# Expert loop of the MoE: semaphore signalling of the half-size block path on the tensor engine, and the split of its output evacuation between the scalar and vector engines

A Trainium2 kernel in raw Bass, reviewed for correctness before it was run.

## The reference

~~~python
import jax
import jax.numpy as jnp
from jax import lax
import numpy as np
D_MODEL = 1024
BATCH = 1
SEQ = 512
DEPTH = 1
GRID_W = 64
CTX_LEN = 256
RET_HEADS = 4
RET_W = D_MODEL // 2
RET_HEAD_DIM = RET_W // RET_HEADS
MLSTM_HEADS = 4
MLSTM_W = D_MODEL // 2
MLSTM_HEAD_DIM = MLSTM_W // MLSTM_HEADS
MIX_W = RET_W + MLSTM_W
GATE_COLS = 4 * MLSTM_HEADS
IN_COLS = 4 * RET_W + 4 * MLSTM_W + GATE_COLS
CONV_W = 3
CHUNK = 128
ROPE_BASE = 10000.0
N_EXPERTS = 64
TOP_K = 8
N_GROUPS = 8
TOPK_GROUPS = 4
EXPERT_FF = 256
SHARED_FF = 256
ROUTED_SCALE = 2.5
EXPERT_BLOCK = 128
N_MOD = 6
EPS = 1e-6
kernel_name = 'hybrid_retention_mlstm_moe_dit_block'
def rmsnorm(x, g):
    x32 = x.astype(jnp.float32)
    y = x32 * lax.rsqrt(jnp.mean(x32 * x32, axis=-1, keepdims=True) + EPS)
    return (y * g.astype(jnp.float32)).astype(x.dtype)
def modulate(h, shift, scale):
    return h * (1.0 + scale) + shift
def head_norm(t, gain):
    t32 = t.astype(jnp.float32)
    mu = jnp.mean(t32, axis=-1, keepdims=True)
    var = jnp.mean(jnp.square(t32 - mu), axis=-1, keepdims=True)
    y = (t32 - mu) * lax.rsqrt(var + EPS)
    B, H, N, Dh = t.shape
    return y.transpose(0, 2, 1, 3).reshape(B, N, H * Dh) * gain.astype(jnp.float32)
def split_heads(t, n_heads):
    B, N, W = t.shape
    return t.reshape(B, N, n_heads, W // n_heads).transpose(0, 2, 1, 3)
def flip_seq(t):
    return None if t is None else jnp.flip(t, axis=2)
def to_chunks(t):
    B, H, N = t.shape[:3]
    return jnp.moveaxis(t.reshape(B, H, N // CHUNK, CHUNK, *t.shape[3:]), 2, 0)
def from_chunks(t):
    t = jnp.moveaxis(t, 0, 2)
    B, H, nc, C = t.shape[:4]
    return t.reshape(B, H, nc * C, *t.shape[4:])
def rope_tables(rows, cols):
    quarter = RET_HEAD_DIM // 4
    freqs = ROPE_BASE ** (-jnp.arange(quarter, dtype=jnp.float32) / quarter)
    ang = jnp.concatenate([rows[:, None] * freqs, cols[:, None] * freqs], axis=-1)
    return jnp.cos(ang), jnp.sin(ang)
def rope_2d(t, cos, sin):
    half = t.shape[-1] // 2
    t1, t2 = t[..., :half], t[..., half:]
    cos = cos.astype(t.dtype)[None, None]
    sin = sin.astype(t.dtype)[None, None]
    return jnp.concatenate([t1 * cos - t2 * sin, t2 * cos + t1 * sin], axis=-1)
def conv3(t, w, b):
    tp = jnp.pad(t, ((0, 0), (1, 1), (0, 0)))
    return tp[:, :-2] * w[0] + tp[:, 1:-1] * w[1] + tp[:, 2:] * w[2] + b
def retention_scan(q, k, v, log_gamma, s0):
    idx = jnp.arange(CHUNK, dtype=jnp.float32)
    lg = log_gamma[:, None]
    k_decay = jnp.exp((CHUNK - 1 - idx) * lg)[None, :, :, None]
    q_decay = jnp.exp((idx + 1) * lg)[None, :, :, None]
    chunk_decay = jnp.exp(CHUNK * log_gamma)[None, :, None, None]
    rel = idx[:, None] - idx[None, :]
    intra = jnp.where(rel >= 0, jnp.exp(jnp.maximum(rel, 0.0) * lg[:, :, None]), 0.0)[None]
    xs = (to_chunks(k), to_chunks(v)) + (() if q is None else (to_chunks(q),))
    def step(S, blk):
        kb, vb = blk[0], blk[1]
        S_next = S * chunk_decay + jnp.einsum('bhcd,bhce->bhde', kb * k_decay, vb)
        if q is None:
            return S_next, None
        qb = blk[2]
        scores = jnp.einsum('bhid,bhjd->bhij', qb, kb) * intra
        out = (jnp.einsum('bhij,bhje->bhie', scores, vb)
               + jnp.einsum('bhid,bhde->bhie', qb * q_decay, S))
        return S_next, out
    s_fin, outs = lax.scan(step, s0, xs)
    return (None if q is None else from_chunks(outs)), s_fin
def mlstm_scan(q, k, v, i_pre, f_pre, state0):
    idx = jnp.arange(CHUNK)
    causal = (idx[:, None] >= idx[None, :])
    log_f = jax.nn.log_sigmoid(f_pre)
    xs = (to_chunks(k), to_chunks(v), to_chunks(i_pre), to_chunks(log_f)) + (
        () if q is None else (to_chunks(q),))
    def step(carry, blk):
        Cm, n, m = carry
        kb, vb, ib, lfb = blk[0], blk[1], blk[2], blk[3]
        b = jnp.cumsum(lfb, axis=-1)
        b_tot = b[..., -1]
        log_ws = b_tot[..., None] - b + ib
        m_next = jnp.maximum(b_tot + m, jnp.max(log_ws, axis=-1))
        decay_prev = jnp.exp(b_tot + m - m_next)
        ws = jnp.exp(log_ws - m_next[..., None])
        C_next = decay_prev[..., None, None] * Cm + jnp.einsum('bhcd,bhce->bhde', kb * ws[..., None], vb)
        n_next = decay_prev[..., None] * n + jnp.einsum('bhc,bhcd->bhd', ws, kb)
        if q is None:
            return (C_next, n_next, m_next), None
        qb = blk[4]
        log_w = jnp.where(causal, b[..., :, None] - b[..., None, :] + ib[..., None, :], -jnp.inf)
        log_inter = b + m[..., None]
        m_i = jnp.maximum(log_inter, jnp.max(log_w, axis=-1))
        w = jnp.exp(log_w - m_i[..., None])
        inter = jnp.exp(log_inter - m_i)
        scores = jnp.einsum('bhid,bhjd->bhij', qb, kb) * w
        num = (jnp.einsum('bhij,bhje->bhie', scores, vb)
               + inter[..., None] * jnp.einsum('bhid,bhde->bhie', qb, Cm))
        den = jnp.sum(scores, axis=-1) + inter * jnp.einsum('bhid,bhd->bhi', qb, n)
        h = num / jnp.maximum(jnp.abs(den), jnp.exp(-m_i))[..., None]
        return (C_next, n_next, m_next), h
    s_fin, outs = lax.scan(step, state0, xs)
    return (None if q is None else from_chunks(outs)), s_fin
def zero_states(B):
    r = jnp.zeros((B, RET_HEADS, RET_HEAD_DIM, RET_HEAD_DIM), jnp.float32)
    m = (jnp.zeros((B, MLSTM_HEADS, MLSTM_HEAD_DIM, MLSTM_HEAD_DIM), jnp.float32),
         jnp.zeros((B, MLSTM_HEADS, MLSTM_HEAD_DIM), jnp.float32),
         jnp.zeros((B, MLSTM_HEADS), jnp.float32))
    return (r, r, m, m)
def mixer_sublayer(h, rope, init, w_in, log_decay, ret_norm_g, conv_w, conv_b,
                   gate_b, mlstm_norm_g, w_out, with_output):
    B, N, _ = h.shape
    R, M = RET_W, MLSTM_W
    p = h @ w_in
    rq, rk, rv, rg = p[..., :R], p[..., R:2 * R], p[..., 2 * R:3 * R], p[..., 3 * R:4 * R]
    o0 = 4 * R
    mqk = jax.nn.silu(conv3(p[..., o0:o0 + 2 * M], conv_w, conv_b))
    mv = p[..., o0 + 2 * M:o0 + 3 * M]
    mo = p[..., o0 + 3 * M:o0 + 4 * M]
    gates = (p[..., o0 + 4 * M:].astype(jnp.float32) + gate_b.astype(jnp.float32).reshape(-1))
    gates = gates.reshape(B, N, 4, MLSTM_HEADS).transpose(2, 0, 3, 1)
    i_f, f_f, i_b, f_b = gates[0], gates[1], gates[2], gates[3]
    rq = split_heads(rq, RET_HEADS) * (RET_HEAD_DIM ** -0.5)
    rk = split_heads(rk, RET_HEADS)
    if rope is not None:
        rq = rope_2d(rq, *rope)
        rk = rope_2d(rk, *rope)
    rv = split_heads(rv, RET_HEADS)
    mq = split_heads(mqk[..., :M], MLSTM_HEADS)
    mk = split_heads(mqk[..., M:], MLSTM_HEADS) * (MLSTM_HEAD_DIM ** -0.5)
    mv = split_heads(mv, MLSTM_HEADS)
    log_gamma = -jnp.exp(log_decay.astype(jnp.float32))
    qr = rq if with_output else None
    qm = mq if with_output else None
    rs_f, rs_b, ms_f, ms_b = init
    ret_f, rs_f = retention_scan(qr, rk, rv, log_gamma[0], rs_f)
    ret_b, rs_b = retention_scan(flip_seq(qr), flip_seq(rk), flip_seq(rv), log_gamma[1], rs_b)
    ml_f, ms_f = mlstm_scan(qm, mk, mv, i_f, f_f, ms_f)
    ml_b, ms_b = mlstm_scan(flip_seq(qm), flip_seq(mk), flip_seq(mv), flip_seq(i_b), flip_seq(f_b), ms_b)
    states = (rs_f, rs_b, ms_f, ms_b)
    if not with_output:
        return None, states
    ret = head_norm(ret_f + flip_seq(ret_b), ret_norm_g) * jax.nn.silu(rg.astype(jnp.float32))
    mls = head_norm(ml_f + flip_seq(ml_b), mlstm_norm_g) * jax.nn.sigmoid(mo.astype(jnp.float32))
    y = jnp.concatenate([ret, mls], axis=-1).astype(h.dtype) @ w_out
    return y, states
def swiglu(t, wg, wu, wd):
    return (jax.nn.silu(t @ wg) * (t @ wu)) @ wd
def routed_experts(t, eidx, wts, w_gate, w_up, w_down):
    T, D = t.shape
    A = T * TOP_K
    e_flat = eidx.reshape(-1)
    tok_flat = jnp.repeat(jnp.arange(T, dtype=jnp.int32), TOP_K)
    w_flat = wts.reshape(-1)
    order = jnp.argsort(e_flat)
    e_s, tok_s, w_s = e_flat[order], tok_flat[order], w_flat[order]
    sizes = jnp.zeros((N_EXPERTS,), jnp.int32).at[e_flat].add(1)
    starts = jnp.cumsum(sizes) - sizes
    padded = (sizes + EXPERT_BLOCK - 1) // EXPERT_BLOCK * EXPERT_BLOCK
    pends = jnp.cumsum(padded)
    pstarts = pends - padded
    dest = pstarts[e_s] + (jnp.arange(A, dtype=jnp.int32) - starts[e_s])
    P = -(-(A + N_EXPERTS * (EXPERT_BLOCK - 1)) // EXPERT_BLOCK) * EXPERT_BLOCK
    NB = P // EXPERT_BLOCK
    buf_tok = jnp.zeros((P,), jnp.int32).at[dest].set(tok_s)
    buf_w = jnp.zeros((P,), t.dtype).at[dest].set(w_s)
    block_e = jnp.clip(jnp.searchsorted(pends, jnp.arange(NB, dtype=jnp.int32) * EXPERT_BLOCK,
                                        side='right'), 0, N_EXPERTS - 1)
    def body(y, blk):
        tok, wb, e = blk
        xb = t[tok]
        hb = jax.nn.silu(xb @ w_gate[e]) * (xb @ w_up[e])
        return y.at[tok].add((hb @ w_down[e]) * wb[:, None]), None
    y, _ = lax.scan(body, jnp.zeros_like(t),
                    (buf_tok.reshape(NB, EXPERT_BLOCK), buf_w.reshape(NB, EXPERT_BLOCK), block_e))
    return y
def moe_ffn(h, w_router, router_bias, w_gate, w_up, w_down, ws_gate, ws_up, ws_down):
    B, N, D = h.shape
    T = B * N
    t = h.reshape(T, D)
    scores = jax.nn.sigmoid((t @ w_router).astype(jnp.float32))
    sel = scores + router_bias.astype(jnp.float32)
    grp = lax.top_k(sel.reshape(T, N_GROUPS, N_EXPERTS // N_GROUPS), 2)[0].sum(-1)
    _, gidx = lax.top_k(grp, TOPK_GROUPS)
    gmask = jax.nn.one_hot(gidx, N_GROUPS, dtype=jnp.float32).sum(1) > 0
    emask = jnp.repeat(gmask, N_EXPERTS // N_GROUPS, axis=1)
    _, eidx = lax.top_k(jnp.where(emask, sel, -jnp.inf), TOP_K)
    wts = jnp.take_along_axis(scores, eidx, axis=1)
    wts = wts / jnp.sum(wts, axis=-1, keepdims=True) * ROUTED_SCALE
    routed = routed_experts(t, eidx, wts.astype(t.dtype), w_gate, w_up, w_down)
    shared = swiglu(t, ws_gate, ws_up, ws_down)
    return (routed + shared).reshape(B, N, D)
def setup_inputs(seed: int = 0) -> dict:
    key = jax.random.key(seed)
    ks = jax.random.split(key, 24)
    f32 = jnp.float32
    def nrm(k, shape, scale):
        return jax.random.normal(k, shape, f32) * scale
    D = D_MODEL
    decay_base = jnp.asarray(np.log(-np.log(1.0 - 2.0 ** (-5.0 - np.arange(RET_HEADS)))), dtype=f32)
    fb = jnp.linspace(3.0, 6.0, MLSTM_HEADS, dtype=f32)
    zb = jnp.zeros((MLSTM_HEADS,), f32)
    gate_base = jnp.stack([zb, fb, zb, fb])
    return {
        'x': nrm(ks[0], (BATCH, SEQ, D), 1.0),
        'c': nrm(ks[1], (BATCH, D), 1.0),
        'ctx': nrm(ks[2], (BATCH, CTX_LEN, D), 1.0),
        'c_ctx': nrm(ks[3], (D,), 1.0),
        'w_mod': nrm(ks[4], (DEPTH, D, N_MOD * D), D ** -0.5),
        'b_mod': nrm(ks[5], (DEPTH, N_MOD * D), 0.02),
        'norm_g': 1.0 + nrm(ks[6], (DEPTH, 4, D), 0.05),
        'w_in': nrm(ks[7], (DEPTH, D, IN_COLS), D ** -0.5),
        'ret_log_decay': decay_base[None, None, :] + nrm(ks[8], (DEPTH, 2, RET_HEADS), 0.1),
        'ret_norm_g': 1.0 + nrm(ks[9], (DEPTH, RET_W), 0.05),
        'mlstm_conv_w': nrm(ks[10], (DEPTH, CONV_W, 2 * MLSTM_W), CONV_W ** -0.5),
        'mlstm_conv_b': nrm(ks[11], (DEPTH, 2 * MLSTM_W), 0.02),
        'mlstm_gate_b': gate_base[None] + nrm(ks[12], (DEPTH, 4, MLSTM_HEADS), 0.1),
        'mlstm_norm_g': 1.0 + nrm(ks[13], (DEPTH, MLSTM_W), 0.05),
        'w_out': nrm(ks[14], (DEPTH, MIX_W, D), MIX_W ** -0.5),
        'w_router': nrm(ks[15], (DEPTH, D, N_EXPERTS), D ** -0.5),
        'router_bias': nrm(ks[16], (DEPTH, N_EXPERTS), 0.01),
        'w_gate': nrm(ks[17], (DEPTH, N_EXPERTS, D, EXPERT_FF), D ** -0.5),
        'w_up': nrm(ks[18], (DEPTH, N_EXPERTS, D, EXPERT_FF), D ** -0.5),
        'w_down': nrm(ks[19], (DEPTH, N_EXPERTS, EXPERT_FF, D), EXPERT_FF ** -0.5),
        'ws_gate': nrm(ks[20], (DEPTH, D, SHARED_FF), D ** -0.5),
        'ws_up': nrm(ks[21], (DEPTH, D, SHARED_FF), D ** -0.5),
        'ws_down': nrm(ks[22], (DEPTH, SHARED_FF, D), SHARED_FF ** -0.5),
    }
def reference(x, c, ctx, c_ctx, w_mod, b_mod, norm_g, w_in, ret_log_decay, ret_norm_g,
              mlstm_conv_w, mlstm_conv_b, mlstm_gate_b, mlstm_norm_g, w_out, w_router,
              router_bias, w_gate, w_up, w_down, ws_gate, ws_up, ws_down):
    B, N, D = x.shape
    ROWS = N // GRID_W
    rows = jnp.repeat(jnp.arange(ROWS, dtype=jnp.float32), GRID_W)
    cols = jnp.tile(jnp.arange(GRID_W, dtype=jnp.float32), ROWS)
    rope = rope_tables(rows, cols)
    for l in range(DEPTH):
        last = l == DEPTH - 1
        mod = (jax.nn.silu(c) @ w_mod[l] + b_mod[l]).reshape(B, N_MOD, D)
        sh1, sc1, g1, sh2, sc2, g2 = [mod[:, i][:, None, :] for i in range(N_MOD)]
        mod_c = (jax.nn.silu(c_ctx) @ w_mod[l] + b_mod[l]).reshape(N_MOD, D)
        csh1, csc1, cg1, csh2, csc2, cg2 = [mod_c[i] for i in range(N_MOD)]
        mix_params = (w_in[l], ret_log_decay[l], ret_norm_g[l], mlstm_conv_w[l], mlstm_conv_b[l],
                      mlstm_gate_b[l], mlstm_norm_g[l], w_out[l])
        h_ctx = modulate(rmsnorm(ctx, norm_g[l, 0]), csh1, csc1)
        y_ctx, ctx_states = mixer_sublayer(h_ctx, None, zero_states(ctx.shape[0]), *mix_params,
                                           with_output=not last)
        h_lat = modulate(rmsnorm(x, norm_g[l, 0]), sh1, sc1)
        y_lat, _ = mixer_sublayer(h_lat, rope, ctx_states, *mix_params, with_output=True)
        x = x + g1 * rmsnorm(y_lat, norm_g[l, 1])
        moe_params = (w_router[l], router_bias[l], w_gate[l], w_up[l], w_down[l],
                      ws_gate[l], ws_up[l], ws_down[l])
        if not last:
            ctx = ctx + cg1 * rmsnorm(y_ctx, norm_g[l, 1])
            hc = modulate(rmsnorm(ctx, norm_g[l, 2]), csh2, csc2)
            ctx = ctx + cg2 * rmsnorm(moe_ffn(hc, *moe_params), norm_g[l, 3])
        h = modulate(rmsnorm(x, norm_g[l, 2]), sh2, sc2)
        x = x + g2 * rmsnorm(moe_ffn(h, *moe_params), norm_g[l, 3])
    return x
_drawn_inputs = setup_inputs
def setup_inputs(seed=0):
    import zlib
    import numpy as np
    out = dict(_drawn_inputs(seed))
    spreads = {}
    factors = {'mlstm_conv_b': 6.794}
    for name, (base, spread) in spreads.items():
        noise = np.random.default_rng([zlib.crc32(name.encode()), seed]).standard_normal(out[name].shape)
        drawn = base * np.exp(spread * noise) if base else spread * noise
        out[name] = jnp.asarray(drawn.astype(out[name].dtype))
    for name, factor in factors.items():
        out[name] = (out[name] * factor).astype(out[name].dtype)
    return out
~~~

## The kernel before

This version failed with a data race:

~~~text
RaceCondition: Single-core race (core 0)
WRITE(RING) without proper synchronization with prior op READ(RING) which is PE instruction #1197, but this WRITE is only synchronized with PE instructions through #1196. The current op is SDMA packets on HWDGE queue of SP (qSPDynamicHW) engines 0,1,2,3,4,5,6,7,8,9,10,11,12,13,14,15 (#64 on engine 0).
Prior Instruction I-4833 :  PE Matmult wait:S[w_up_ld0]>=R[PE_tmp_4829] out=[dt.float32@PS_set:[[4096, 64], [1, 256]]] in=[dt.float32@RING_set:[[18432, 128], [2048, 2], [1, 128]], dt.float32@PR_set+3072:[[24600, 128], [1, 64]]] start_tensor_calc=True stop_tensor_calc=False tile_size=(128, 64) tile_position=(0, 0) 
Current Instruction I-3693 :  SP DMACopy out=[dt.float32@RING_set:[[18432, 128], [1, 2048]], R64[SP_bcreg0_lo:SP_bcreg0_hi]] in=[dt.float32@in_w_gate_set:R[SP_tmp_3691][[2048, 128], [1, 2048]], R64[SP_bcreg0_lo:SP_bcreg0_hi]] queue=qSPDynamicHW mode=Copy oob_is_err=True cce_op=AluOpType.bypass single_packet=False ant_dge_precooked=True  update:S[w_gate_ld0]+=16
~~~

Parts that the change does not touch are left out, as marked.

~~~python
from contextlib import ExitStack
import numpy as np
import concourse.bass as bass
from concourse import mybir
F32 = mybir.dt.float32
I32 = mybir.dt.int32
U32 = mybir.dt.uint32
ALU = mybir.AluOpType
ACT = mybir.ActivationFunctionType
AX = mybir.AxisListType
P = 128
D = 1024
KD = D // P
SEQ, CTX = 512, 256
TL, TC = SEQ // P, CTX // P
H = 4
HD = 128
W = H * HD
CHUNKS = TL + TC
GRID_W = 64
NE, TOPK, NG = 64, 8, 8
FF = 256
ROUTED_SCALE = 2.5
EPS = 1e-6
SCALE = HD ** -0.5
BIG = 1e30
U = 3
MAX_BLOCKS = NE + SEQ * TOPK // P - 1
ITERS = -(-MAX_BLOCKS // U)
LIST = U * ITERS + 2
CODES = NE + 1
LEVELS = SEQ // P
SMALL = P // 2
TRASH = SEQ
CONST = {}
# ... lines 36 to 41 left out
NCONST = _at
# ... lines 43 to 104 left out
IN_SLABS = {4: 5 * W, 5: 6 * W, 6: W, 7: 2 * W, 8: 4 * W, 9: 0, 10: 3 * W, 11: 7 * W}
SLABS = 20
NSLOT = 3
NBANK = 6
def build(nc, t, out, upto=5):
    ctx = ExitStack()
    with ctx:
        def sb(name, shape, dt=F32):
            return ctx.enter_context(nc.sbuf_tensor(name, shape, dt))
        def sem(name):
            return ctx.enter_context(nc.semaphore(name))
        h_dram = nc.dram_tensor("h_rows", (SEQ, D), F32, kind="Internal").ap()
        y_dram = nc.dram_tensor("y_rows", (SEQ + P, D), F32, kind="Internal").ap()
        m_dram = nc.dram_tensor("mod_rows", (4, D), F32, kind="Internal").ap()
        CT = sb("CT", [P, NCONST])
        X = sb("X", [P, TL, D])
        RING = sb("RING", [P, U * 6144])
        PR = sb("PR", [P, 24600])
        ST = sb("ST", [P, 2056])
        DM = sb("DM", [P, H, P])
        VECT = sb("VECT", [P, 72])
        CC = sb("CC", [P, 2, KD])
        MM = sb("MM", [P, 2, 16])
        MODA = sb("MODA", [P, 2, KD])
        SS = sb("SS", [P, 6])
        RST = sb("RST", [P, 6])
        WG = sb("WG", [P, KD, 16])
        GT = sb("GT", [P, CHUNKS, 16])
        COL = sb("COL", [P, 12, 16])
        LG = sb("LG", [P, 8])
        RARG = sb("RARG", [P, 3, 8])
        RDEC = sb("RDEC", [P, 3, 8])
        DPB = sb("DPB", [P, H, 12])
        GB = sb("GB", [4, 4])
        MST = sb("MST", [4, 2, 8])
        DEN = sb("DEN", [P, 8])
        IDX = sb("IDX", [P, U, 3], U32)
        WCOL = sb("WCOL", [P, U, 1])
        RHS = sb("RHS", [P, U, TL, 3])
        PS = ctx.enter_context(nc.psum_tensor("PS", [P, 8, 512], F32))
# ... lines 145 to 157 left out
        BLI = CT[0:1, CONST["sel"][0]:CONST["sel"][0] + 6 * LIST + 1].bitcast(I32)
        slab = [ring(s * 4096, 4096).rearrange("p (k n) -> p k n", k=KD) for s in range(NSLOT)]
        HT = ring(12288, 4096).rearrange("p (k n) -> p k n", k=KD)
        HTC = ring(16384, 2048).rearrange("p (k n) -> p k n", k=KD)
        RK = heads(pr(0, 2048))
        RV = heads(pr(2048, 2048))
        MQT = pr(4096, 2048).rearrange("p (h n) -> p h n", h=H)
        MKT = pr(6144, 2048).rearrange("p (h n) -> p h n", h=H)
        MK = heads(pr(8192, 2048))
        RQT = pr(10240, 2048).rearrange("p (h n) -> p h n", h=H)
        RKT = pr(12288, 2048).rearrange("p (h n) -> p h n", h=H)
        MV = heads(pr(14336, 2064), 129)
        RKC = heads(pr(16400, 1024))
        RVC = heads(pr(17424, 1024))
        MVC = heads(pr(18448, 1032), 129)
        MKC = heads(pr(19480, 1024))
        RG = pr(20504, 2048).rearrange("p (t n) -> p t n", t=TL)
        MO = pr(22552, 2048).rearrange("p (t n) -> p t n", t=TL)
        MKTC = pr(10240, 1024).rearrange("p (h n) -> p h n", h=H)
        XN = pr(12288, 6144).rearrange("p (t n) -> p t n", t=6)
        XC = pr(4096, 2048).rearrange("p (t n) -> p t n", t=TC)
        VEC = ring(0, P, 72)
        MODROW = ST[0:2, 0:2048]
        ACC = ST[:, 0:1024].rearrange("p (b n) -> p b n", b=2)
        RQS = ST[:, 1024:2048].rearrange("p (b n) -> p b n", b=2)
# ... lines 183 to 209 left out
        with nc.Block() as block:
# ... lines 211 to 238 left out
            def _(act):
# ... lines 240 to 264 left out
                for n, (what, _, i) in enumerate(jobs):
# ... lines 266 to 283 left out
                    if what == "mod1":
                        ins = nc.scalar.copy(MODROW[:, i * 512:(i + 1) * 512], PS[0:2, bank, :])
                    elif what == "xT":
                        ins = nc.scalar.activation(HT[:, i, :], full, ACT.Identity, bias=MM[:, 0, i:i + 1], scale=MODA[:, 0, i:i + 1])
                    elif what == "xcT":
                        ins = nc.scalar.activation(HTC[:, i, :], full[:, 0:CTX], ACT.Identity, bias=MM[:, 1, i:i + 1], scale=MODA[:, 1, i:i + 1])
                    elif what == "gate":
                        ins = nc.scalar.copy(GT[:, :, :].rearrange("p c n -> p (c n)"), full[:, 0:96])
                    elif what in ("mv", "rv", "rk"):
                        lat, cx = {"mv": (MV, MVC), "rv": (RV, RVC), "rk": (RK, RKC)}[what]
                        dst = lat[:, i] if i < TL else cx[:, i - TL]
                        ins = nc.scalar.copy(dst[:, :, 0:HD], full.rearrange("p (h d) -> p h d", h=H))
                    elif what == "mkT":
                        dst = MK[:, i] if i < TL else MKC[:, i - TL]
                        ins = nc.scalar.copy(dst, full.rearrange("p (h d) -> p h d", h=H))
                    elif what in ("rkT", "rqT"):
                        dst = (RKT if what == "rkT" else RQT)[:, :, i * P:(i + 1) * P]
                        ins = nc.scalar.copy(dst, full.rearrange("p (h d) -> p h d", h=H))
                    elif what == "rg":
                        ins = nc.scalar.activation(RG[:, i, :], full, ACT.Silu)
                    elif what == "mo":
                        ins = nc.scalar.activation(MO[:, i, :], full, ACT.Sigmoid)
                    elif what == "mod2":
                        if i >= 2:
                            act.wait_ge(ms_st[i % 2], 16 * (i // 2))
                        ins = nc.scalar.copy(ACC[0:1, i % 2, :], full[0:1, :])
                    ins.then_inc(ps_free[bank], 1)
                    if what == "mod2":
# ... lines 312 to 316 left out
            def _(dve):
# ... lines 318 to 344 left out
                for n, (what, _, i) in enumerate(jobs):
# ... lines 346 to 360 left out
                    elif what in ("mk", "mkc", "mq"):
                        dve.wait_ge(ps_full, n + 1)
                        N = CTX if what == "mkc" else SEQ
# ... lines 364 to 393 left out
            def _(pe):
                pe.wait_ge(ld_const, 16)
                pe.wait_ge(ld_vec, 16 * 6)
                for n, (what, s, i) in enumerate(jobs):
# ... lines 398 to 421 left out
                    elif what in ("mk", "mkc", "mq"):
                        evacuated(pe, at["xcT", KD - 1])
                        h = HTC if what == "mkc" else HT
                        N = CTX if what == "mkc" else SEQ
# ... lines 426 to 448 left out
        UNITS = 2 * CHUNKS
        STEPS = CHUNKS
# ... lines 451 to 458 left out
        KINDS = {
# ... lines 460 to 471 left out
        GR = rows4(0, 3072).rearrange("p (k n) -> p k n", k=4)
        BB = rows4(3072, 1536).rearrange("p (d n) -> p d n", d=2)
        AR = rows4(4608, 1536).rearrange("p (d n) -> p d n", d=2)
        AA = rows4(6144, 1536).rearrange("p (d n) -> p d n", d=2)
        TT = ring(7680, 1536)
        LF = rows4(9216, 1536).rearrange("p (d n) -> p d n", d=2)
        ZF = rows4(10752, 1536).rearrange("p (d n) -> p d n", d=2)
# ... lines 479 to 481 left out
        DPE = sb("DPE", [4, 12])
        OR = ring(12288, 2048).rearrange("p (t h n) -> p t h n", t=TL, h=H)
        OM = ring(14336, 2048).rearrange("p (t h n) -> p t h n", t=TL, h=H)
        PT = ring(16384, 512).rearrange("p (h n) -> p h n", h=H)
        KDB = ring(16896, 512).rearrange("p (h n) -> p h n", h=H)
        ZE = ring(17408, 512).rearrange("p (h n) -> p h n", h=H)
        PT2 = ring(17920, 512).rearrange("p (h n) -> p h n", h=H)
        KWB = ring(9216, 512).rearrange("p (h n) -> p h n", h=H)
        TI = ring(9728, 516).rearrange("p (a n) -> p a n", a=2)
        ND = ring(10752, 516)
        SR = ST[:, 0:1024].rearrange("p (d h n) -> p d h n", d=2, h=H)
        SM = ST[:, 1024:2056].rearrange("p (d h n) -> p d h n", d=2, h=H)
# ... lines 494 to 503 left out
        with nc.Block() as block:
# ... lines 505 to 512 left out
            def _(act):
                for g in range(CHUNKS):
                    pos = TC + g if g < TL else g - TL
                    act.wait_ge(gT_full, g + 1)
                    nc.scalar.copy(GR[:, :, pos * P:(pos + 1) * P],
                                   PS[0:4, g, :].rearrange("p (k n) -> p k n", k=4)).then_inc(gT_out, 1)
                act.wait_ge(rows_ok, 1)
# ... lines 520 to 522 left out
                act.wait_ge(rows_ok, 2)
                nc.scalar.copy(TTd[0:4], AR).then_inc(exp_ok, 1)
                nc.scalar.activation(TTd[32:36], W1, ACT.Exp).then_inc(exp_ok, 1)
                nc.scalar.activation(TTd[64:68], W2, ACT.Exp, scale=-1.0).then_inc(exp_ok, 1)
# ... lines 527 to 529 left out
                for n in range(UNITS):
# ... lines 531 to 546 left out
                    if n in KINDS["intra"]:
                        act.wait_ge(r_out, upto_unit("intra", n))
                        nc.scalar.copy(OR[:, c], PS[:, 1, :].rearrange("p (h n) -> p h n", h=H)).then_inc(ro_ok, 1)
                    act.wait_ge(m_in, upto_unit("lat", n))
                    wait(act, nd_ok, upto_unit("lat", n - 1))
# ... lines 552 to 750 left out
        WO = ring(0, 8192).rearrange("p (k n) -> p k n", k=KD)
        WR = ring(8192, 512).rearrange("p (k n) -> p k n", k=KD)
        RB = ring(8704, NE)
        SHG = pr(0, 2048).rearrange("p (k n) -> p k n", k=KD)
        SHU = pr(2048, 2048).rearrange("p (k n) -> p k n", k=KD)
        SHD = pr(4096, 2048).rearrange("p (c n) -> p c n", c=2)
        HT2 = pr(6144, 4096).rearrange("p (k n) -> p k n", k=KD)
        BC = pr(10240, 4096).rearrange("p (m n) -> p m n", m=4)
        YN = pr(14336, 1024)
        YT = pr(15360, 1024).rearrange("p (k n) -> p k n", k=KD)
        TB = pr(16384, 1024)
        HP = pr(17408, 2048).rearrange("p (b n) -> p b n", b=2)
        GAIN = pr(19456, 1024)
        FOLD = [ring(8768, 1024), ring(9792, 1024), ring(10816, 1024), ring(16384, 1024), ring(17408, 1024), ST[:, 0:1024], ST[:, 1024:2048]]
        SHS = ST[:, 0:512].rearrange("p (b n) -> p b n", b=2)
        SHH = ST[:, 512:1024].rearrange("p (b n) -> p b n", b=2)
        SHT = ST[:, 1024:1536].rearrange("p (b c n) -> p b c n", b=2, c=2)
        SHY = pr(14336, 2048).rearrange("p (b n) -> p b n", b=2)
        ZERO = pr(16384, 1024)
        RWL = pr(22520, 2080).rearrange("p (t l c w) -> p t l c w", t=TL, l=LEVELS, w=2)
        RWLc = pr(22520, 2080).rearrange("p (t c w) -> p t c w", t=TL, w=2)
        BNS = ring(11840, 48).rearrange("p (j n) -> p j n", n=6)
        MVR = ring(11888, 16).rearrange("p (j n) -> p j n", n=2)
# ... lines 774 to 776 left out
        SC = rt(0, 256).rearrange("p (t e) -> p t e", t=TL)
        SEL = rt(256, 64)
        SELM = rt(320, 64)
        REP = rt(384, 64)
        MSK = rt(448, 256).rearrange("p (t e) -> p t e", t=TL)
        WGT = rt(704, 256).rearrange("p (t e) -> p t e", t=TL)
        M8 = rt(960, 64)
        GRP = rt(1024, 12)
        G8 = rt(1036, 12)
        GRR = rt(1048, 12)
        GMK = rt(1060, 8)
        GNEG = rt(1068, 8)
        T8 = rt(1076, 8)
        WS = rt(1084, 2)
        CNT = rt(1090, 4)
        PEND = rt(1096, 1)
        CMP = rt(1100, LIST)
        CMP2 = rt(1200, LIST)
        BIGE = rt(1300, 1)
        JST = rt(1302, 3 * LIST + 1)
        BLF = ring(16384, 7 * LIST, 1).rearrange("p (a n) -> p a n", a=7)
# ... lines 798 to 833 left out
        with nc.Block() as block:
# ... lines 835 to 866 left out
            def _(act):
                def norm_std(i, dst, src_ss):
                    return nc.scalar.activation(dst, src_ss, ACT.Sqrt, bias=const("eps"), scale=1.0 / D)
                def mixed(i):
# ... lines 871 to 873 left out
                    if i:
                        act.wait_ge(z_full, i)
                    nc.scalar.copy(YT.rearrange("p (b k) n -> p b (k n)", b=2), PS[:, 0:2, :]).then_inc(yT_out, 1)
                def residual(i):
                    act.wait_ge(z_full, i + 1)
# ... lines 879 to 884 left out
                    act.wait_ge(hT_full, i + 1)
                    nc.scalar.copy(HT2[:, :, i * P:(i + 1) * P], PS[:, 4:6, :].rearrange("p b (k n) -> p (b k) n", n=P)).then_inc(hT_out, 1)
                mixed(0)
                for i in range(1, TL):
# ... lines 889 to 893 left out
                for i in range(TL):
# ... lines 895 to 898 left out
                    act.wait_ge(sT_full, i + 1)
                    nc.scalar.copy(SHT[:, i % 2], PS[:, 4, 0:FF].rearrange("p (c n) -> p c n", c=2)).then_inc(sT_out, 1)
                    act.wait_ge(sd_full, i + 1)
                    if i >= 2:
                        act.wait_ge(y_st_s[i % 2], 16 * (i // 2))
                    nc.scalar.copy(SHY[:, i % 2, 0:512], PS[:, 2, :]).then_inc(sd_out, 1)
                    nc.scalar.copy(SHY[:, i % 2, 512:1024], PS[:, 3, :]).then_inc(sd_out, 1)
            @block.vector
            def _(dve):
# ... lines 908 to 1115 left out
        XB = pr(0, 1024 * U).rearrange("p (u n) -> p u n", u=U)
        XBT = pr(3072, 1024 * U).rearrange("p (u k n) -> p u k n", u=U, k=KD)
        YB = pr(6144, 1024 * U).rearrange("p (u n) -> p u n", u=U)
        OH = pr(9216, 512).rearrange("p (t n) -> p t n", t=TL)
        SG = pr(14336, FF * U).rearrange("p (u n) -> p u n", u=U)
        HB = pr(15104, FF * U).rearrange("p (u n) -> p u n", u=U)
        HBT = pr(15872, FF * U).rearrange("p (u n) -> p u n", u=U)
        EQ = pr(16640, U)
        EQ2 = pr(16644, U)
        ED = [ring(u * 6144 + 4096, 2048).rearrange("p (c n) -> p c n", c=2) for u in range(U)]
# ... lines 1126 to 1128 left out
        EGU = [ring(u * 6144, 4096).rearrange("p (m k c n) -> p k c m n", m=2, k=KD, c=2) for u in range(U)]
        y_half = y_dram.rearrange("r (s n) -> (r s) n", s=2)
        CODE, EXPERT, SMALLS, SLOT, AFTER, LEVEL = (m * LIST for m in range(6))
# ... lines 1132 to 1134 left out
        x_ld = [sem(f"x_ld{u}") for u in range(U)]
        g_full, gu_used = sem("e_gf"), sem("e_guf")
        sp_round, act_round, dve_round, pe_round = (sem(n + "_round") for n in ("sp", "act", "dve", "pe"))
        rhs_ok, oh_ok, idx_full, eq_ok, idx_ok, xT_full, xT_out = (sem("e_" + n) for n in (
            "rhs", "oh", "idxf", "eq", "idx", "xTf", "xTo"))
        silu2_ok, hid2_ok, h2T_full, h2T_out, y_full, y_act, y_dve = (sem("e_" + n) for n in (
            "silu", "hid", "hTf", "hTo", "yf", "yact", "ydve"))
        gather_go, scatter_go = sem("gather_go"), sem("scatter_go")
        def rounds(eng):
            return eng.snap(eng.value_load(BLI[0:1, 6 * LIST:6 * LIST + 1], min_val=1, max_val=ITERS))
        with nc.Block() as block:
            @block.sync
            def _(sp):
                def load(m, j, u):
                    dst = ring(u * 6144 + weights[m][1], 2048)
                    src = w_src[m][bass.ds(entry(sp, EXPERT, j, NE - 1), 1)]
                    if m < 2:
                        src = src.rearrange("e p n -> (e p) n")
                    else:
                        dst, src = dst.rearrange("p (k n) -> p k n", k=2), src.rearrange("e p k n -> (e p) k n")
                    sp.dma_start(dst, src).then_inc(w_ld[m][u], 16)
                for u in range(U):
                    level = sp.snap(entry(sp, LEVEL, u, LEVELS - 1))
                    with sp.If(level < 1):
                        for m in range(3):
                            load(m, u, u)
                    with sp.Else():
                        for m in range(3):
                            sp.sem_inc(w_ld[m][u], 16)
                n_rounds = rounds(sp)
                with sp.Fori(0, ITERS - 1) as i:
                    with sp.If(i + 1 < n_rounds):
                        for u in range(U):
                            j = i * U + (U + u)
                            level = sp.snap(entry(sp, LEVEL, j, LEVELS - 1))
                            with sp.If(level < 1):
                                done = sp.snap(entry(sp, AFTER, j, LIST))
                                for m in range(3):
                                    sp.wait_ge(gu_used if m < 2 else y_full, done)
                                    load(m, j, u)
                            with sp.Else():
                                for m in range(3):
                                    sp.wait_ge(w_ld[m][u], i * 16 + 16)
                                    sp.sem_inc(w_ld[m][u], 16)
                        sp.sem_inc(sp_round, 1)
            @block.gpsimd
            def _(pool):
                def gather(j, u, v):
                    small = pool.snap(entry(pool, SMALLS, j, 1))
                    pool.wait_ge(idx_ok, v)
                    pool.sem_inc(gather_go, 1)
                    with pool.If(small > 0):
                        nc.gpsimd.indirect_dma_start(
                            out=XB[0:SMALL, u], out_offset=None, in_=h_dram,
                            in_offset=bass.IndirectOffsetOnAxis(ap=IDX[0:SMALL, u, 0:1], axis=0)).then_inc(x_ld[u], 16)
                    with pool.Else():
                        nc.gpsimd.indirect_dma_start(
                            out=XB[:, u], out_offset=None, in_=h_dram,
                            in_offset=bass.IndirectOffsetOnAxis(ap=IDX[:, u, 0:1], axis=0)).then_inc(x_ld[u], 16)
                gather(0, 0, 1)
                gather(1, 1, 2)
                n_rounds = rounds(pool)
                with pool.Fori(0, ITERS) as i:
                    with pool.If(i < n_rounds):
                        for u in range(U):
                            pool.wait_ge(xT_full, i * U + (u + 1))
                            gather(i * U + (u + 2), (u + 2) % U, i * U + (u + 3))
                            small = pool.snap(entry(pool, SMALLS, i * U + u, 1))
                            pool.wait_ge(y_act, i * U + (u + 1))
                            pool.wait_ge(y_dve, i * U + (u + 1))
                            pool.wait_ge(sc_done, i * (16 * U) + 16 * (u + 1))
                            pool.sem_inc(scatter_go, 1)
                            with pool.If(small > 0):
                                nc.gpsimd.indirect_dma_start(
                                    out=y_half, out_offset=bass.IndirectOffsetOnAxis(ap=IDX[:, u, 2:3], axis=0),
                                    in_=YB[:, u, 0:512], in_offset=None, compute_op=ALU.add).then_inc(sc_done, 16)
                            with pool.Else():
                                nc.gpsimd.indirect_dma_start(
                                    out=y_dram, out_offset=bass.IndirectOffsetOnAxis(ap=IDX[:, u, 1:2], axis=0),
                                    in_=YB[:, u], in_offset=None, compute_op=ALU.add).then_inc(sc_done, 16)
                        pool.sem_inc(scatter_go, 1)
                pool.wait_ge(sc_done, n_rounds * (16 * U) + 16)
                pool.wait_ge(x_ld[1], n_rounds * 16 + 16)
            @block.scalar
            def _(act):
                def xT_evacuate(u, v):
                    act.wait_ge(xT_full, v)
                    for half in range(2):
                        ins = nc.scalar.copy(XBT[:, u, half * 4:half * 4 + 4, :], PS[:, 2 + half, :].rearrange("p (k n) -> p k n", k=4))
                    ins.then_inc(xT_out, 1)
                xT_evacuate(0, 1)
                n_rounds = rounds(act)
                with act.Fori(0, ITERS) as i:
                    with act.If(i < n_rounds):
                        for u in range(U):
                            small = act.snap(entry(act, SMALLS, i * U + u, 1))
                            act.wait_ge(g_full, i * U + (u + 1))
                            with act.If(small > 0):
                                nc.scalar.activation(SG[:, u, 0:P], PS[:, 0, 0:P], ACT.Silu).then_inc(silu2_ok, 1)
                                xT_evacuate((u + 1) % U, i * U + (u + 2))
                                act.wait_ge(y_full, i * U + (u + 1))
                                nc.scalar.copy(YB[:, u, 0:256], PS[:, 6, 0:256]).then_inc(y_act, 1)
                            with act.Else():
                                nc.scalar.activation(SG[:, u], PS[:, 0, 0:FF], ACT.Silu).then_inc(silu2_ok, 1)
                                xT_evacuate((u + 1) % U, i * U + (u + 2))
                                act.wait_ge(y_full, i * U + (u + 1))
                                nc.scalar.copy(YB[:, u, 0:512], PS[:, 6, :]).then_inc(y_act, 1)
                        act.sem_inc(act_round, 1)
            @block.vector
            def _(dve):
                def one_hot(j, u, v):
                    code = entry(dve, CODE, j, CODES * LEVELS - 1)
                    nc.vector.tensor_copy(RHS[:, u, :, 0:2], RWLc[:, :, bass.ds(code, 1), :].rearrange("p t c w -> p t (c w)")).then_inc(rhs_ok, 1)
                    small = entry(dve, SMALLS, j, 1)
                    slots = CT[:, bass.ds(small * P + CONST["iota"][0], P)]
                    dve.wait_ge(rhs_ok, v)
                    for c in range(TL):
                        ins = nc.vector.tensor_scalar(OH[:, c], slots, RHS[:, u, c, 0:1], None, ALU.is_equal)
                    ins.then_inc(oh_ok, 1)
                def indices(u, v):
                    dve.wait_ge(idx_full, v)
                    nc.vector.tensor_scalar(IDX[:, u, 0:1], PS[:, 5, 1:2], 1.0, 0.0, ALU.subtract, ALU.max)
                    nc.vector.tensor_copy(WCOL[:, u], PS[:, 5, 0:1])
                    nc.vector.tensor_scalar(EQ[:, u:u + 1], PS[:, 5, 1:2], 0.0, const("trash"), ALU.is_equal, ALU.mult).then_inc(eq_ok, 1)
                    dve.wait_ge(eq_ok, 2 * v - 1 if isinstance(v, int) else v + v - 1)
                    nc.vector.tensor_scalar(EQ2[:, u:u + 1], EQ[:, u:u + 1], 2.0, const("half"), ALU.mult, ALU.add).then_inc(eq_ok, 1)
                    nc.vector.tensor_scalar(IDX[:, u, 1:2], PS[:, 5, 1:2], 1.0, EQ[:, u:u + 1], ALU.subtract, ALU.add)
                    dve.wait_ge(eq_ok, v + v)
                    nc.vector.tensor_scalar(IDX[:, u, 2:3], PS[:, 5, 1:2], 2.0, EQ2[:, u:u + 1], ALU.mult, ALU.add).then_inc(idx_ok, 1)
                one_hot(0, 0, 1)
                indices(0, 1)
                one_hot(1, 1, 2)
                indices(1, 2)
                n_rounds = rounds(dve)
                with dve.Fori(0, ITERS) as i:
                    with dve.If(i < n_rounds):
                        for u in range(U):
                            ahead = (u + 2) % U
                            one_hot(i * U + (u + 2), ahead, i * U + (u + 3))
                            small = dve.snap(entry(dve, SMALLS, i * U + u, 1))
                            dve.wait_ge(silu2_ok, i * U + (u + 1))
                            dve.wait_ge(gu_used, i * U + (u + 1))
                            with dve.If(small > 0):
                                nc.vector.scalar_tensor_tensor(out=HB[:, u, 0:P], in0=SG[:, u, 0:P], scalar=WCOL[:, u], in1=PS[:, 0, P:2 * P],
                                                               op0=ALU.mult, op1=ALU.mult).then_inc(hid2_ok, 1)
                                dve.wait_ge(h2T_full, i * U + (u + 1))
                                nc.vector.tensor_copy(HBT[:, u, 0:P], PS[:, 4, 0:P]).then_inc(h2T_out, 1)
                            with dve.Else():
                                nc.vector.scalar_tensor_tensor(out=HB[:, u], in0=SG[:, u], scalar=WCOL[:, u], in1=PS[:, 1, 0:FF],
                                                               op0=ALU.mult, op1=ALU.mult).then_inc(hid2_ok, 1)
                                dve.wait_ge(h2T_full, i * U + (u + 1))
                                nc.vector.tensor_copy(HBT[:, u], PS[:, 4, 0:FF]).then_inc(h2T_out, 1)
                            dve.wait_ge(sc_done, i * (16 * U) + 16 * (u + 1))
                            indices(ahead, i * U + (u + 3))
                            dve.wait_ge(y_full, i * U + (u + 1))
                            with dve.If(small > 0):
                                nc.vector.tensor_copy(YB[:, u, 256:512], PS[:, 6, 256:512]).then_inc(y_dve, 1)
                            with dve.Else():
                                nc.vector.tensor_copy(YB[:, u, 512:1024], PS[:, 7, :]).then_inc(y_dve, 1)
                        dve.sem_inc(dve_round, 1)
            @block.tensor
            def _(pe):
                def slots(u, v):
                    pe.wait_ge(oh_ok, v)
                    for c in range(TL):
                        last = nc.tensor.matmul(PS[:, 5, 0:2], OH[:, c], RHS[:, u, c, 1:3], start=c == 0, stop=c == TL - 1)
                    last.then_inc(idx_full, 1)
                def transpose_x(u, arrived):
                    pe.wait_ge(x_ld[u], arrived)
                    for k in range(KD):
                        last = nc.tensor.transpose(PS[:, 2 + k // 4, (k % 4) * P:(k % 4 + 1) * P], XB[:, u, k * P:(k + 1) * P], ident)
                    last.then_inc(xT_full, 1)
                slots(0, 1)
                slots(1, 2)
                transpose_x(0, 16)
                n_rounds = rounds(pe)
                with pe.Fori(0, ITERS) as i:
                    with pe.If(i < n_rounds):
                        for u in range(U):
                            small = pe.snap(entry(pe, SMALLS, i * U + u, 1))
                            pe.wait_ge(xT_out, i * U + (u + 1))
                            with pe.If(small > 0):
                                for m in range(2):
                                    pe.wait_ge(w_ld[m][u], i * 16 + 16)
                                for k in range(KD):
                                    for c in range(2):
                                        last = nc.tensor.matmul(PS[c * SMALL:(c + 1) * SMALL, 0, 0:FF], XBT[:, u, k, 0:SMALL], EGU[u][:, k, c],
                                                                start=k == 0, stop=k == KD - 1)
                                last.then_inc(g_full, 1)
                                pe.sem_inc(gu_used, 1)
                                transpose_x((u + 1) % U, i * 16 + (32 if u == U - 1 else 16))
                                pe.wait_ge(idx_ok, i * U + (u + 2))
                                slots((u + 2) % U, i * U + (u + 3))
                                pe.wait_ge(hid2_ok, i * U + (u + 1))
                                nc.tensor.transpose(PS[:, 4, 0:P], HB[:, u, 0:P], ident).then_inc(h2T_full, 1)
                                pe.wait_ge(h2T_out, i * U + (u + 1))
                                pe.wait_ge(w_ld[2][u], i * 16 + 16)
                                for c in range(2):
                                    for half in range(2):
                                        last = nc.tensor.matmul(PS[half * SMALL:(half + 1) * SMALL, 6, :], HBT[:, u, c * SMALL:(c + 1) * SMALL],
                                                                ED[u][:, c, half * 512:(half + 1) * 512], start=c == 0, stop=c == 1)
                                last.then_inc(y_full, 1)
                            with pe.Else():
                                slot = pe.snap(entry(pe, SLOT, i * U + u, (U - 1) * 6144))
                                def w(at0, n):
                                    return RING[:, bass.ds(slot + at0, n)]
                                for m, done in enumerate((g_full, gu_used)):
                                    pe.wait_ge(w_ld[m][u], i * 16 + 16)
                                    for k in range(KD):
                                        last = nc.tensor.matmul(PS[:, m, 0:FF], XBT[:, u, k, :], w(m * 2048 + k * FF, FF), start=k == 0, stop=k == KD - 1)
                                    last.then_inc(done, 1)
                                transpose_x((u + 1) % U, i * 16 + (32 if u == U - 1 else 16))
                                pe.wait_ge(hid2_ok, i * U + (u + 1))
                                for c in range(2):
                                    last = nc.tensor.transpose(PS[:, 4, c * P:(c + 1) * P], HB[:, u, c * P:(c + 1) * P], ident)
                                last.then_inc(h2T_full, 1)
                                pe.wait_ge(idx_ok, i * U + (u + 2))
                                slots((u + 2) % U, i * U + (u + 3))
                                pe.wait_ge(h2T_out, i * U + (u + 1))
                                pe.wait_ge(w_ld[2][u], i * 16 + 16)
                                for half in range(2):
                                    for c in range(2):
                                        last = nc.tensor.matmul(PS[:, 6 + half, :], HBT[:, u, c * P:(c + 1) * P], w(4096 + c * 1024 + half * 512, 512),
                                                                start=c == 0, stop=c == 1)
                                last.then_inc(y_full, 1)
                        pe.sem_inc(pe_round, 1)
        if upto == 4:
            return
        YL = ring(0, TL * D).rearrange("p (t n) -> p t n", t=TL)
        TB2 = pr(0, 2 * D).rearrange("p (b n) -> p b n", b=2)
        RF = pr(2 * D, 2 * TL).rearrange("p (t n) -> p t n", n=2)
        yl_ld = [sem(f"yl_ld{i}") for i in range(TL)]
        fin_sq, fin_sd, fin_ok, out_st = (sem(n) for n in ("fin_sq", "fin_sd", "fin_ok", "out_st"))
        with nc.Block() as block:
            @block.sync
            def _(sp):
                for i in range(TL):
                    sp.dma_start(YL[:, i], y_dram[i * P:(i + 1) * P, :]).then_inc(yl_ld[i], 16)
                for i in range(TL):
                    sp.wait_ge(fin_ok, i + 1)
                    sp.dma_start(out[0, i * P:(i + 1) * P, :], X[:, i]).then_inc(out_st, 16)
                sp.wait_ge(out_st, 16 * TL)
            @block.scalar
            def _(act):
                for i in range(TL):
                    act.wait_ge(yl_ld[i], 16)
                    if i >= 2:
                        act.wait_ge(fin_ok, i - 1)
                    nc.scalar.activation(TB2[:, i % 2], YL[:, i], ACT.Square, accum_out=RF[:, i, 0:1]).then_inc(fin_sq, 1)
                    act.wait_ge(fin_sq, i + 1)
                    nc.scalar.activation(RF[:, i, 1:2], RF[:, i, 0:1], ACT.Sqrt, bias=const("eps"), scale=1.0 / D).then_inc(fin_sd, 1)
            @block.vector
            def _(dve):
                for i in range(TL):
                    dve.wait_ge(fin_sd, i + 1)
                    own(dve, dve_own, dve_n, nc.vector.reciprocal(RF[:, i, 1:2], RF[:, i, 1:2]))
                    own(dve, dve_own, dve_n, nc.vector.scalar_tensor_tensor(out=TB2[:, i % 2], in0=YL[:, i], scalar=RF[:, i, 1:2], in1=BC[:, 3],
                                                                            op0=ALU.mult, op1=ALU.mult))
                    nc.vector.tensor_tensor(X[:, i], X[:, i], TB2[:, i % 2], ALU.add).then_inc(fin_ok, 1)
NAMES = ["x", "c", "ctx", "c_ctx", "w_mod", "b_mod", "norm_g", "w_in", "ret_log_decay", "ret_norm_g", "mlstm_conv_w",
         "mlstm_conv_b", "mlstm_gate_b", "mlstm_norm_g", "w_out", "w_router", "router_bias", "w_gate", "w_up", "w_down",
         "ws_gate", "ws_up", "ws_down"]
def kernel(**inputs):
    import numpy as _np
    import concourse.bacc as _bacc
    from concourse import mybir as _mybir
    from concourse.bass_utils import run_bass_kernel_spmd as _run
    nc = _bacc.Bacc("TRN2", target_bir_lowering=False, num_devices=1)
    arrays, args = {}, {}
    for name in NAMES + ["consts"]:
        a = constants() if name == "consts" else _np.ascontiguousarray(inputs[name])
        arrays[f"in_{name}"] = a
        args[name] = nc.dram_tensor(f"in_{name}", a.shape, _mybir.dt.from_np(a.dtype), kind="ExternalInput").ap()
    out = nc.dram_tensor("out_0", (1, SEQ, D), F32, kind="ExternalOutput").ap()
# ... lines 1409 to 1412 left out
~~~

## The change

Small blocks pack two 64-token column halves into one PSUM bank. The change hangs both of their completion signals on matmuls: `g_full` on the last matmul of half 0 and `gu_used` on the last matmul of half 1, so the weight reload and the readers of bank 0 wait for finished work. The scalar engine waits for `gu_used` on small blocks and evacuates all of bank 6 itself. The vector engine only posts its `y_dve` count there, so the two engines no longer share that bank.

~~~diff
--- before.py
+++ after.py
@@ -1227,15 +1227,16 @@
                 with act.Fori(0, ITERS) as i:
                     with act.If(i < n_rounds):
                         for u in range(U):
                             small = act.snap(entry(act, SMALLS, i * U + u, 1))
-                            act.wait_ge(g_full, i * U + (u + 1))
                             with act.If(small > 0):
+                                act.wait_ge(gu_used, i * U + (u + 1))
                                 nc.scalar.activation(SG[:, u, 0:P], PS[:, 0, 0:P], ACT.Silu).then_inc(silu2_ok, 1)
                                 xT_evacuate((u + 1) % U, i * U + (u + 2))
                                 act.wait_ge(y_full, i * U + (u + 1))
-                                nc.scalar.copy(YB[:, u, 0:256], PS[:, 6, 0:256]).then_inc(y_act, 1)
+                                nc.scalar.copy(YB[:, u, 0:512], PS[:, 6, :]).then_inc(y_act, 1)
                             with act.Else():
+                                act.wait_ge(g_full, i * U + (u + 1))
                                 nc.scalar.activation(SG[:, u], PS[:, 0, 0:FF], ACT.Silu).then_inc(silu2_ok, 1)
                                 xT_evacuate((u + 1) % U, i * U + (u + 2))
                                 act.wait_ge(y_full, i * U + (u + 1))
                                 nc.scalar.copy(YB[:, u, 0:512], PS[:, 6, :]).then_inc(y_act, 1)
@@ -1287,9 +1288,9 @@
                             dve.wait_ge(sc_done, i * (16 * U) + 16 * (u + 1))
                             indices(ahead, i * U + (u + 3))
                             dve.wait_ge(y_full, i * U + (u + 1))
                             with dve.If(small > 0):
-                                nc.vector.tensor_copy(YB[:, u, 256:512], PS[:, 6, 256:512]).then_inc(y_dve, 1)
+                                dve.sem_inc(y_dve, 1)
                             with dve.Else():
                                 nc.vector.tensor_copy(YB[:, u, 512:1024], PS[:, 7, :]).then_inc(y_dve, 1)
                         dve.sem_inc(dve_round, 1)
             @block.tensor
@@ -1319,10 +1320,10 @@
                                 for k in range(KD):
                                     for c in range(2):
                                         last = nc.tensor.matmul(PS[c * SMALL:(c + 1) * SMALL, 0, 0:FF], XBT[:, u, k, 0:SMALL], EGU[u][:, k, c],
                                                                 start=k == 0, stop=k == KD - 1)
-                                last.then_inc(g_full, 1)
-                                pe.sem_inc(gu_used, 1)
+                                        if k == KD - 1:
+                                            last.then_inc((g_full, gu_used)[c], 1)
                                 transpose_x((u + 1) % U, i * 16 + (32 if u == U - 1 else 16))
                                 pe.wait_ge(idx_ok, i * U + (u + 2))
                                 slots((u + 2) % U, i * U + (u + 3))
                                 pe.wait_ge(hid2_ok, i * U + (u + 1))
~~~

## The check

The check is the build for the chip, then a run in the instruction-level simulator with its race detector on. The run must end, and the outputs must be finite and agree with the reference within bounds. The ways it can end:

A. it passes
B. a data race: two accesses to the same memory (SBUF, PSUM or DRAM) that nothing orders, a PSUM bank conflict among them
C. a semaphore race: a wait that different increments can meet, or an increment or clear that is not ordered with a wait and can change what the wait sees
D. deadlock or hang: instructions wait on each other for ever, whether the build finds the cycle, the simulator stops, or the run times out
E. NaN or inf turns up in an output or on the way
F. wrong values: finite, but they differ from the reference by more than the check allows
G. a read of memory that was never written or still holds another tile's data, or an access out of bounds
H. the build refuses the kernel: no space, an operand or instruction that the hardware rules do not allow, or a check of the builder such as low-precision accumulation
I. the chip stops the program with an error

## The review, before the run

Write b = i*U+u for the block number.

**RING, the reported race.** SP overwrites gate and up weights after `sp.wait_ge(gu_used if m < 2 else y_full, done)`. Previously a small block raised `gu_used` with `pe.sem_inc`, a sequencer instruction. The Trainium skill's PSUM page says such an increment is not a completion signal. The report fits: the write was ordered only up to #1196, and #1197 is the first matmul of the block (`start_tensor_calc=True`, waiting on `w_up_ld0`). Now `last.then_inc((g_full, gu_used)[c], 1)` fires at k=7, with c=1 issued last. Matmuls complete in program order, so `gu_used` covers all 16 reads of `EGU[u]`. `y_full` was already attached to the final matmul, which covers `ED[u]`.

**Counts.** Each small block gives one `g_full` and one `gu_used`, as each large block does. All increments now come from PE instructions in order. ACT skips `g_full` on small blocks, but the large branch waits for `b+1`, which still matches.

**Bank 0.** ACT waits for `gu_used`, so both column halves are written. DVE reads columns P:2P only after `silu2_ok`, so the two readers do not overlap. PE rewrites the bank in b+1 after `xT_out >= b+2`, which follows ACT's Silu, and after `hid2_ok >= b+1`, which follows DVE's read.

**Bank 6.** The old code let ACT and DVE read disjoint columns of one bank after the same `y_full`. That was a collision. ACT is now the only reader. PE rewrites it in b+1 only after `h2T_out`, which depends on `hid2_ok`, then on Silu b+1, which ACT issues after copy b. On large blocks DVE reads bank 7, which is separate.

**YB.** ACT now writes `YB[:, u, 0:512]`, exactly what the small scatter reads, and the copy carries `y_act`. For reuse, scatter b-3 must be finished. `y_full` for b follows PE's `idx_ok >= b+2`. Those indices were made in DVE's block b-1 after `sc_done >= 16*b`. With 16 present at the start, that means scatters through b-2 have ended.

**y_dve, the place that deserves the least trust.** It now mixes a sequencer `dve.sem_inc(y_dve, 1)` with engine increments. Suppose block b-1 is large and b small: the increment must not overtake copy b-1. It follows the wait on `y_full >= b+1`, and PE reached that only after `h2T_out >= b+1`. That signal comes from a DVE copy queued behind copy b-1. The wait on `sc_done >= 16*(b+1)` also requires scatter b-1, which waited for `y_dve >= b`. No data depends on the small increment: ACT wrote YB, and `IDX` is covered by the `idx_ok` wait inside `gather`.

**Deadlock.** Apart from `xT_out >= b+1`, which ACT raises before its own step for this block, PE raises `gu_used` before it waits for anything from ACT or DVE in this block. ACT then runs Silu and evacuates the next transpose. DVE needs scatter b-1, which Pool issued in its previous step. No cycle appears.

**Accumulation.** The c=0 and c=1 groups share bank 0 but use quadrants 0-1 and 2-3, so their start flags do not clear each other. The bank 6 halves behave the same way.

**Layout.** `EGU[u][:, k, c]` gives gate then up for one 128-wide chunk. The HB transpose yields columns c*64+token. `HBT[:, u, c*SMALL:...]` meets `ED[u][:, c, ...]`. Rows half*64+token match `y_half` with IDX column 2.

**Uninitialised data.** The gather fills only XB rows 0:64 and the transpose reads all 128. The region previously held SHG and SHU, and small blocks use only the first 64 transposed columns.

**Not visible.** The construction of `SMALLS`, `SLOT` and `AFTER`, and the `half` constant, are left out. Small blocks must own slot u, since `EGU[u]` is static. The report is consistent with `AFTER` naming the right block.

Chances: A 0.78, B 0.09, C 0.04, D 0.02, E 0.01, F 0.03, G 0.01, H 0.01, I 0.01.

Forecast: A

## The result

The version passed the check.

## Why

**The weight ring.** The earlier run decides this place. SP's gate load into `RING` was ordered only through PE #1196, while #1197, a `RING` read by PE, was still open.

That matmul has `start_tensor_calc=True`, reads `RING` at offset 0, writes `PS` from partition 0 and waits on `w_up_ld0`. It is therefore a k=0, c=0 matmul of a small block in slot 0. SP's wait is on `gu_used`, and the old small branch raised that count with `pe.sem_inc(gu_used, 1)`. The Trainium skill's PSUM page says a sequencer increment can fire while the matmul before it is still in flight.

The new line is `last.then_inc((g_full, gu_used)[c], 1)`, reached only at k = 7. The order there is c=0, then c=1, so `gu_used` sits on the sixteenth and last read of `EGU[u]`. With the two names swapped, `gu_used` would rise one matmul early and that read would again be uncovered (not run).

**Bank 0.** The same edit moves `g_full` to half 0. At that moment half 1's last matmul may still be writing partitions 64 to 127, while ACT's Silu reads all 128 partitions of columns 0:P. The small branch therefore needs `act.wait_ge(gu_used, i * U + (u + 1))`. Leaving the old shared `g_full` wait in place would have made a PSUM race (not run).

DVE reads columns P:2P after `silu2_ok` and `gu_used`. PE rewrites the bank in the next block only after `xT_out`, which ACT raises behind its Silu, and after this block's `hid2_ok`.

**Bank 6 and YB.** ACT is now the only reader of bank 6 in both branches. Its copy carries `y_act` and fills `YB[:, u, 0:512]`, which is all that the small scatter reads.

For the rewrite in block b+1, PE waits for `h2T_out`. That leads back through `hid2_ok` to ACT's Silu of b+1, which is queued behind copy b.

For reuse of the `YB` slot, `y_full` of block b follows PE's `idx_ok >= b+2`. Those indices were made in DVE's block b-1, after `sc_done >= 16*b`. With the one extra 16 that the final wait `n_rounds * (16 * U) + 16` implies, scatters through b-2 have ended, and b-3 is among them.

**`y_dve`.** Pool still waits for `y_dve >= b+1` on every block, so the small branch must count. Removing DVE's copy without `dve.sem_inc(y_dve, 1)` would have left Pool waiting for ever (not run).

The sequencer increment is harmless here because DVE writes no `YB` bytes in a small block. It cannot overtake the previous increment either. `dve.wait_ge(sc_done, i * (16 * U) + 16 * (u + 1))` comes first, scatter b-1 is part of that count, and that scatter needed `y_dve >= b`.

**Totals.** Each block, small or large, adds one to `g_full`, `gu_used`, `y_act` and `y_dve`, so every wait keeps its number when the two kinds alternate.

**Not settled.** The change bundles the signal repair with the bank 6 change, and no run has one without the other. The report names only `RING`, so whether the old shared read of bank 6 would have failed next is not run. The tables behind `SMALLS`, `SLOT` and `AFTER` are left out. That they hold is known only from the pass on the inputs used.

## On a chip

The Trainium skill's PSUM page says that two engines on one bank and quadrant at once raise an error even for two reads, and the outcome depends on when they overlap. The code shown orders the accesses to banks 0 and 6 in the expert loop, but nothing shown is a run on a chip, and the parts left out could not be checked for this.

## The review in hindsight

The forecast was right. The deciding step is the `RING` paragraph: it matched #1197 to the first matmul of a small block, saw that `pe.sem_inc` was not a completion signal, and checked that c=1 is issued last, so `gu_used` covers all sixteen reads.

The `y_dve` paragraph is also sound. It took the one place where a sequencer increment newly stands beside engine increments, and showed with `sc_done` that the count is already b before the new increment.

One phrase goes too far: "That was a collision." The old code left the two reads of bank 6 unordered, so they could collide, but no run reported it. The bank 0 paragraph also passes lightly over why ACT's wait had to change: `g_full` moved to half 0, so the old wait would no longer have covered the other half.

## What to carry to other kernels

When a buffer's release is signalled by a sequencer increment after an engine instruction, move the increment onto the last instruction that reads the buffer, and confirm by loop order which one that is and that every other read of the buffer completes before it. When a signal moves to an earlier instruction, visit every waiter of it and ask whether it still covers all the bytes they read. When one engine's share of a job is removed, keep its count, and check that a bare increment can neither overtake an older one nor stand for data.
